# A change to a kernel

A Trainium2 kernel in raw Bass. Each change is traced through the code before it is run; then its result is given, and at the end why.

## The inputs

From the reference program:

~~~python
D_MODEL = 1024
BATCH = 1
SEQ = 512
DEPTH = 1
HEAD_DIM = 64
RWKV_HEADS = 8
RWKV_DIM = RWKV_HEADS * HEAD_DIM
LORA_W = 64
LORA_A = 64
LORA_G = 128
RWKV_COLS = 3 * RWKV_DIM + LORA_W + LORA_A + LORA_G
ATTN_PATTERNS = ((128, 1), (512, 4), (2048, 16))
ATTN_HEADS_PER_GROUP = 4
ATTN_HEADS = ATTN_HEADS_PER_GROUP * len(ATTN_PATTERNS)
ATTN_DIM = ATTN_HEADS * HEAD_DIM
ATTN_COLS = 3 * ATTN_DIM
ATTN_OUT_DIM = ATTN_HEADS_PER_GROUP * HEAD_DIM
ROT_DIM = HEAD_DIM // 4
ROPE_THETA = 500000.0
N_BRANCH = 2
IN_COLS = RWKV_COLS + ATTN_COLS + N_BRANCH * D_MODEL
MOE_GROUPS = 4
EXPERTS_PER_GROUP = 8
N_EXPERTS = MOE_GROUPS * EXPERTS_PER_GROUP
TOP_K_INNER = 2
D_EXPERT = D_MODEL // 2
MOE_BLOCK = 128
NORM_EPS = 1e-6
GN_EPS = 64e-5
DEPTH_2 = 2
CHUNK = 64
N_HEADS_A = 8
N_IDX_HEADS = 8
D_IDX = 64
TOPK_MAX = 256
Q_BLOCK = 128
N_HEADS_B = 8
N_PAST_CHUNKS = 8
BAND = (N_PAST_CHUNKS + 1) * CHUNK
REL_LO = -(CHUNK - 1)
REL_HI = 256
N_REL = REL_HI - REL_LO + 1
EPS = 1e-6
def setup_inputs(seed=0):
    out = dict(first_inputs(seed))
    for name, value in second_inputs(seed + 1).items():
        if name != "x":
            out[name + "_2"] = value
    return out
def setup_inputs(seed=0):
    import zlib
    import numpy as np
    out = dict(_drawn_inputs(seed))
    spreads = {}
    factors = {'gn_w': 2.832,
     'q_norm_g': 8.0,
     'k_norm_g': 8.0,
     'b_merge': 4.344,
     'b_router_group': 4.395,
     'b_router_expert': 3.527,
     'g_mix_2': 8.0,
     'b_in_2': 7.071,
     'qn_a_2': 8.0,
     'kn_a_2': 8.0,
     'qn_b_2': 8.0,
     'kn_b_2': 8.0,
     'rel_bias_2': 8.0,
     'g_ffn_2': 6.74}
    for name, (base, spread) in spreads.items():
        noise = np.random.default_rng([zlib.crc32(name.encode()), seed]).standard_normal(out[name].shape)
        drawn = base * np.exp(spread * noise) if base else spread * noise
        out[name] = jnp.asarray(drawn.astype(out[name].dtype))
    for name, factor in factors.items():
        out[name] = (out[name] * factor).astype(out[name].dtype)
    return out
~~~

## The kernel

This version passes the check below. Parts that the changes do not touch are left out, as marked.

~~~python
from contextlib import ExitStack
import numpy as np
import concourse.bass as bass
from concourse import mybir
F32 = mybir.dt.float32
I32 = mybir.dt.int32
ALU = mybir.AluOpType
ACT = mybir.ActivationFunctionType
AX = mybir.AxisListType.X
NEG = -1e30
SENT = -3e38
EPS = 1e-6
COLS = {}
_n = 0
for _name, _w in [("norm1", 8), ("mup", 14), ("mun", 14), ("wd0", 8), ("ag0", 8), ("kk", 4), ("ka", 4), ("rk", 4),
                  ("bm", 16), ("norm2", 8), ("c", 8),
                  ("bada0", 48), ("gmix0", 8), ("gffn0", 8), ("bg0", 16),
                  ("bada1", 48), ("gmix1", 8), ("gffn1", 8), ("bg1", 16)]:
    COLS[_name] = (_n, _w)
    _n += _w
NCOLS = _n
CONS = {}
_n = 0
for _name, _w in [("ident", 128), ("ones", 128), ("blk", 128), ("ist", 64), ("US", 64), ("LS", 64), ("UI", 64),
                  ("LI", 64), ("DU", 64), ("DL", 64), ("OU", 64), ("OL", 64), ("reset", 512), ("invf", 8),
                  ("chunk", 128), ("before", 128), ("tok", 4)]:
    CONS[_name] = (_n, _w)
    _n += _w
NCONS = _n
def constants():
    c = np.zeros((128, NCONS), np.float32)
    def put(name, v):
        o, w = CONS[name]
        c[:, o:o + w] = v
    p = np.arange(128)[:, None]
    q = np.arange(128)[None, :]
    put("ident", p == q)
    put("ones", 1.0)
    put("blk", (p // 64) == (q // 64))
    r = p % 64
    t = np.arange(64)[None, :]
    same = (r // 16) == (t // 16)
    put("ist", r == t)
    put("US", r < t)
    put("LS", r > t)
    put("UI", r <= t)
    put("LI", r >= t)
    put("DU", (r < t) & same)
    put("DL", (r > t) & same)
    put("OU", (r < t) & ~same)
    put("OL", (r > t) & ~same)
    put("reset", (np.arange(512)[None, :] % 64 != 0) * 1.0)
    half = np.arange(8, dtype=np.float32)
    put("invf", (np.float32(500000.0) ** (-(half * np.float32(2.0 / 16)))).astype(np.float32)[None, :])
    put("chunk", np.where((p < 64) & (q >= 64), NEG, 0.0))
    put("before", p < q)
    put("tok", p + 128 * np.arange(4)[None, :])
    rel = p - (np.arange(896)[None, :] - 384)
    a = np.abs(rel)
    m = [(a <= 64), (a <= 256) & (a % 4 == 0), (a <= 1024) & (a % 16 == 0)]
    toe = np.stack([np.where(x, 0.0, NEG) for x in m], 1).astype(np.float32).reshape(128, 3 * 896)
    return c, toe
class Sem:
    def __init__(self, handle, step):
        self.h, self.step, self.v = handle, step, 0
class Engine:
    def __init__(self, sem):
        self.sem, self.q, self.seen = sem, [], {}
def flat(deps):
    for d in deps:
        if d is None:
            continue
        if isinstance(d, list):
            yield from flat(d)
        else:
            yield d
def wait(eng, deps):
    for sem, v in flat(deps):
        if eng.seen.get(id(sem), 0) < v:
            eng.seen[id(sem)] = v
            eng.q.append(lambda e, s=sem, v=v: e.wait_ge(s.h, v) and None)
def op(eng, fn, *deps):
    wait(eng, deps)
    eng.sem.v += 1
    eng.q.append(lambda e: fn(e).then_inc(eng.sem.h, 1))
    return (eng.sem, eng.sem.v)
def program(nc, T, out, dbg=None):
    ctx = ExitStack()
    sem_n = [0]
    def newsem(step=1):
        sem_n[0] += 1
        return Sem(ctx.enter_context(nc.semaphore(f"s{sem_n[0]}")), step)
    PE, V, A, G, SP = (Engine(newsem()) for _ in range(5))
    TOP = 52000
    arena = ctx.enter_context(nc.sbuf_tensor("arena", [128, TOP], F32))
    psum = ctx.enter_context(nc.psum_tensor("psum", [128, 8, 512], F32))
    pos = [0]
    def al(*shape):
        n = int(np.prod(shape))
        a = arena[:, pos[0]:pos[0] + n]
        pos[0] += n
        assert pos[0] <= TOP, pos[0]
        if len(shape) == 2:
            a = a.rearrange("p (a b) -> p a b", a=shape[0])
        if len(shape) == 3:
            a = a.rearrange("p (a b c) -> p a b c", a=shape[0], b=shape[1])
        return a
    def v(fn, *deps):
        return op(V, fn, (V.sem, V.sem.v), *deps)
    def s(fn, *deps):
        return op(A, fn, (A.sem, A.sem.v), *deps)
    def mm(items, *deps):
        def fn(e):
            for o, l, r, a, b in items:
                i = e.matmul(o, l, r, start=a, stop=b)
            return i
        return op(PE, fn, *deps)
    def tp(items, *deps):
        def fn(e):
            for o, i_ in items:
                i = e.transpose(o, i_, ident)
            return i
        return op(PE, fn, *deps)
    def dma(eng, sem, o, i, *deps):
        wait(eng, deps)
        sem.v += 16
        eng.q.append(lambda e: e.dma_start(o, i).then_inc(sem.h, 16))
        return (sem, sem.v)
    def barrier():
        pts = [(x.sem, x.sem.v) for x in (PE, V, A, G)]
        for x in (PE, V, A, G):
            wait(x, pts)
    free = [None] * 8
    turn = [0]
    held = set()
    def bank():
        while turn[0] % 8 in held:
            turn[0] += 1
        i = turn[0] % 8
        turn[0] += 1
        return i, psum[:, i, :], free[i]
    NW = 3
    ring = al(NW, 4096)
    wsem = [newsem(16) for _ in range(NW)]
    wfree = [None] * NW
    wturn = [0]
    nring = [NW]
    def wload(src, nk, w):
        i = wturn[0] % nring[0]
        wturn[0] += 1
        view = ring[:, i, 0:nk * w].rearrange("p (k n) -> p k n", k=nk)
        t = dma(SP, wsem[i], view, src.rearrange("(k p) n -> p k n", p=128), wfree[i])
        return i, view, t
    cpool = [newsem(16) for _ in range(12)]
    cturn = [0]
    def small(o, i, *deps):
        dma(G, cpool[cturn[0]], o, i, *deps)
    def load_done():
        c = cpool[cturn[0]]
        cturn[0] = (cturn[0] + 1) % len(cpool)
        n = cpool[cturn[0]]
        wait(G, [(n, n.v)])
        return (c, c.v)
    def small1(o, i, *deps):
        small(o, i, *deps)
        return load_done()
    def tt(o, a, b, f, *deps):
        return v(lambda e: e.tensor_tensor(o, a, b, f), *deps)
    def ts(o, a, s1, s2, f1, f2=None, *deps):
        if f2 is None:
            return v(lambda e: e.tensor_scalar(o, a, s1, s2, f1), *deps)
        return v(lambda e: e.tensor_scalar(o, a, s1, s2, f1, f2), *deps)
    def stt(o, a, sc, b, f1, f2, *deps):
        return v(lambda e: e.scalar_tensor_tensor(out=o, in0=a, scalar=sc, in1=b, op0=f1, op1=f2), *deps)
    def act(o, a, f, *deps, **kw):
        return s(lambda e: e.activation(o, a, f, **kw), *deps)
    def red(o, a, f, *deps):
        return v(lambda e: e.tensor_reduce(o, a, AX, f), *deps)
    def cp(o, a, *deps):
        return v(lambda e: e.tensor_copy(o, a), *deps)
    def acp(o, a, *deps):
        return s(lambda e: e.activation(o, a, ACT.Copy), *deps)
    M, AD, SU, MX = ALU.mult, ALU.add, ALU.subtract, ALU.max
    con = al(NCONS)
    colb = al(NCOLS)
    X = al(4, 1024)
    hT = al(8, 512)
    small(con, T["con"])
    small(colb, T["cols"])
    small(X, T["x"][0].rearrange("(t p) d -> p t d", p=128))
    C0 = load_done()
    def K(name, lo=0, hi=None):
        o, w = CONS[name]
        return con[:, o + lo:o + (w if hi is None else hi)]
    def col(name, i):
        return colb[:, COLS[name][0] + i:COLS[name][0] + i + 1]
    ident = K("ident")
    cact = al(8)
    mods = al(96)
    arow = al(512)
    persistent = pos[0]
    def bc(a, n):
        return a.unsqueeze(1).to_broadcast([a.shape[0], n, a.shape[1]])
    def bci(a, w):
        return a.unsqueeze(2).to_broadcast([a.shape[0], a.shape[1], w])
    def rsqrt(o, a, scale, eps, *deps):
        ts(o, a, scale, eps, M, AD, *deps)
        act(o, o, ACT.Sqrt, (V.sem, V.sem.v))
        return v(lambda e: e.reciprocal(o, o), (A.sem, A.sem.v))
    def norm_T(scale, shift, *deps):
        m = pos[0]
        ss = al(4)
        rs = al(4)
        xn = al(4, 1024)
        for t in range(4):
            q = act(xn[:, t, :], X[:, t, :], ACT.Square, *deps, accum_out=ss[:, t:t + 1])
        q = rsqrt(rs, ss, 1.0 / 1024, EPS, q)
        for t in range(4):
            q = ts(xn[:, t, :], X[:, t, :], rs[:, t:t + 1], None, M, None, q)
        for k in range(8):
            i, b, f = bank()
            p = tp([(b[:, t * 128:(t + 1) * 128], xn[:, t, k * 128:(k + 1) * 128]) for t in range(4)], q, f, C0)
            if shift is None:
                free[i] = ts(hT[:, k, :], b, scale(k), None, M, None, p)
            else:
                free[i] = ts(hT[:, k, :], b, scale(k), shift(k), M, AD, p)
        pos[0] = m
        return (V.sem, V.sem.v)
    filler = [None]
    def work(n=1):
        for _ in range(n):
            if filler[0] is not None and next(filler[0], "end") == "end":
                filler[0] = None
    def gemm_T(src, w, evac, *deps):
        nk = src.shape[0] // 128
        sl, W, t = wload(src, nk, w)
        for cb in range(w // 128):
            i, b, f = bank()
            p = mm([(b, W[:, k, cb * 128:(cb + 1) * 128], hT[:, k, :], k == 0, k == nk - 1) for k in range(nk)],
                   t, f, *deps)
            free[i] = evac(cb, b, p)
        wfree[sl] = (PE.sem, PE.sem.v)
    def gemm_N(XT, src, w, evac, *deps, background=0):
        nk = src.shape[0] // 128
        sl, W, t = wload(src, nk, w)
        for tb in range(4):
            i, b, f = bank()
            p = mm([(b[:, 0:w], XT[:, k, tb * 128:(tb + 1) * 128], W[:, k, :], k == 0, k == nk - 1)
                    for k in range(nk)], t, f, *deps)
            free[i] = evac(tb, b[:, 0:w], p)
            work(background)
        wfree[sl] = (PE.sem, PE.sem.v)
    flip = [0]
    def evac_copy(o, b, p):
        flip[0] ^= 1
        return acp(o, b, p) if flip[0] else cp(o, b, p)
    def allpts():
        return [(V.sem, V.sem.v), (A.sem, A.sem.v)]
    def rope_tables(posi):
        cs = al(4, 8)
        sn = al(4, 8)
        m = pos[0]
        pf = al(4)
        ang = al(4, 8)
        k = al(4, 8)
        pi_ = al(4).bitcast(I32)
        small(pi_, posi)
        cp(pf, pi_, load_done())
        tt(ang, bci(pf, 8), bc(K("invf"), 4), M, C0)
        for o, off in ((sn, 0.0), (cs, 1.0)):
            ts(k, ang, float(np.float32(1 / (2 * np.pi))), 12582912.0, M, AD)
            ts(k, k, 12582912.0, None, SU)
            c1 = 6.28125
            c2 = float(np.float32(np.round((2 * np.pi - c1) * 2 ** 20) / 2 ** 20))
            c3 = float(np.float32(2 * np.pi - c1 - c2))
            stt(o, k, -c1, ang, M, AD)
            stt(o, k, -c2, o, M, AD)
            stt(o, k, -c3, o, M, AD)
            if off:
                ts(o, o, float(np.pi / 2), None, AD)
                ts(k, o, float(np.pi), float(-2 * np.pi), ALU.is_gt, M)
                tt(o, o, k, AD)
            ts(o, o, 3.1415925, -3.1415925, ALU.min, MX)
            act(o, o, ACT.Sin, (V.sem, V.sem.v))
            wait(V, [(A.sem, A.sem.v)])
        pos[0] = m
        return cs, sn
    def head_norm(Z, H, g):
# ... lines 289 to 291 left out
        for t in range(4):
            tt(sq, Z[:, t, :], Z[:, t, :], M)
            red(ss[:, t, :], sq.rearrange("p (h d) -> p h d", d=64), AD)
        rsqrt(ss, ss, 1.0 / 64, EPS)
        for t in range(4):
            z = Z[:, t, :].rearrange("p (h d) -> p h d", d=64)
            tt(z, z, bci(ss[:, t, :], 64), M)
            tt(z, z, bc(g, H), M)
        pos[0] = m
    def head_rope(Z, H, cs, sn):
        m = pos[0]
        a, b, c, d = (al(H, 8) for _ in range(4))
        for t in range(4):
            z = Z[:, t, :].rearrange("p (h d) -> p h d", d=64)
            t1, t2 = z[:, :, 0:8], z[:, :, 8:16]
            co, si = bc(cs[:, t, :], H), bc(sn[:, t, :], H)
            tt(a, t1, co, M)
            tt(b, t2, si, M)
            tt(c, t2, co, M)
            tt(d, t1, si, M)
            tt(t1, a, b, SU)
            tt(t2, c, d, AD)
        pos[0] = m
    def transpose_heads(Z, n, OT, *deps):
        for j in range(n):
            i, b, f = bank()
            p = tp([(b[:, t * 128:(t + 1) * 128], Z[:, t, j * 128:(j + 1) * 128]) for t in range(4)], f, C0, *deps)
            free[i] = evac_copy(OT[:, j, :], b, p)
    def transpose_pad(Z, n, OT, *deps):
        z = op(G, lambda e: e.memset(OT, 0.0), *deps)
        for j in range(n):
            i, b, f = bank()
            p = tp([(b[:, t * 128:(t + 1) * 128], Z[:, t, j * 128:(j + 1) * 128]) for t in range(4)], f, C0, *deps)
            q1 = acp(OT[0:64, 2 * j, :], b[0:64, :], p, z)
            q2 = cp(OT[64:128, 2 * j + 1, :], b[64:128, :], p, z)
            free[i] = [q1, q2]
        return [q1, q2]
    def attention(jobs, wmax, *deps):
        m = pos[0]
        NS, NP = 3, 2
        S = al(NS, wmax)
        PT = al(NP, wmax)
        nm = al(NS, 1)
        l = al(NS, 1)
        n_ = len(jobs)
# ... lines 337 to 367 left out
        def out_(n):
            pieces, o, half = jobs[n]
            up = n % NP
            vs = [x for pc in pieces for x in pc[3]]
            nv = len(vs)
            i, b, f = bank()
            p = mm([(b[half, 0:128], vs[j], PT[:, up, j * 128:(j + 1) * 128], j == 0, j == nv - 1)
                    for j in range(nv)], f, ptd[n])
            pv[up] = p
            free[i] = evac_copy(o, b[half, 0:128], p)
# ... lines 378 to 384 left out
        pos[0] = m
    D = dbg or {}
    def tap(name, ap, dst):
        if name in D:
            small(D[name] if dst is None else dst(D[name]), ap, (PE.sem, PE.sem.v), allpts())
            done = load_done()
            for x in (PE, V, A, G):
                wait(x, [done])
    h1 = norm_T(lambda k: col("norm1", k), None, C0)
    cc_ = colb[:, COLS["c"][0]:COLS["c"][0] + 8]
# ... lines 395 to 418 left out
        free[i_m] = cp(mods, bm[:, 0:96], rfree)
# ... lines 420 to 423 left out
    US = al(14, 512)
    m_raw = pos[0]
    U = al(14, 514)
# ... lines 427 to 443 left out
    pos[0] = m_raw
# ... lines 445 to 457 left out
    LD = load_done()
# ... lines 459 to 464 left out
    hp = [slice(0, 64), slice(64, 128)]
    def c3(a):
        return a.rearrange("p (c t) -> p c t", t=64)
    def each(o, l, r, *deps):
        items = []
        for c in range(8):
            cc = slice(c * 64, c * 64 + 64)
            for h in hp:
                rr = r[h, cc] if r.shape[1] == 512 else r[h, :]
                items.append((o[h, cc], l[h, cc], rr, True, True))
        return mm(items, *deps)
    nring[0] = 2
# ... lines 477 to 480 left out
    def prepare(pr, d, kk, t1, Vn, kds, vn_done, out):
        rT, kT = US[:, pr, :], US[:, 4 + pr, :]
        R, W1T, U1, MrbT, MrkT, Bn, Kn, e1 = out
# ... lines 484 to 490 left out
        free[i] = q
# ... lines 492 to 494 left out
        free[i] = q
# ... lines 496 to 502 left out
        q1 = act(e3, cum, ACT.Exp, scale=-1.0)
# ... lines 504 to 527 left out
        US_, UI_, DU_, DL_, OU_ = ("US", "UI", "DU", "DL", "OU") if d == 0 else ("LS", "LI", "DL", "DU", "OL")
        def masked(o, l, r, name):
            i, b, f = bank()
            p = each(b, l, r, f, ready)
            free[i] = tt(c3(o), c3(b), bc(K(name), 8), M, p)
            return i, b, p
# ... lines 534 to 542 left out
        last = free[i] = tt(c3(Lt), c3(b), bc(K(OU_), 8), M, p)
        yield
        R0 = lw
        last = tt(c3(R0), c3(Dt), bc(ist, 8), AD)
        def prod(o, l, r, add=None, *deps):
            nonlocal last
            i, b, f = bank()
            p = each(b, l, r, f, last, *deps)
            if add is None:
                last = free[i] = cp(o, b, p)
            else:
                last = free[i] = tt(o, b, add, AD, p)
# ... lines 555 to 562 left out
    for pr in range(4):
# ... lines 564 to 575 left out
        free[i] = q
# ... lines 577 to 581 left out
        free[i] = vn_done = acp(Vn, b, p)
        G_ = [[al(512) for _ in range(8)] for _ in range(2)]
# ... lines 584 to 589 left out
        pos[0] = m_d
        bon = al(8)
        Y = al(512)
# ... lines 593 to 596 left out
        free[i] = cp(bon, b[:, 0:8], p)
        yb = []
        for d in range(2):
            i, b, f = bank()
            held.add(i)
            yb.append((i, b))
            wait(PE, [f])
        st = [al(2, 64) for _ in range(2)]
        sp_ = [al(64) for _ in range(2)]
        SA = [al(64) for _ in range(2)]
# ... lines 607 to 650 left out
        red(mean, c3(Y), AD)
        ts(mean, mean, 1.0 / 64, None, M)
        tt(c3(Y), c3(Y), bci(mean, 64), SU)
        tt(t1, Y, Y, M)
        q = red(var, c3(t1), AD)
        rsqrt(var, var, 1.0 / 64, 64e-5, q)
        tt(c3(Y), c3(Y), bci(var, 64), M)
        tt(c3(Y), c3(Y), bc(gnw[:, pr, :], 8), M)
        tt(c3(Y), c3(Y), bc(gnb[:, pr, :], 8), AD)
        tt(c3(t1), c3(Vn), bci(bon, 64), M)
        tt(Y, Y, t1, AD)
        i, b, f = bank()
        p = mm([(b[hp[h], c * 64:c * 64 + 64], US[:, 13, c * 64:c * 64 + 64],
                 gup[:, (2 * pr + h) * 64:(2 * pr + h) * 64 + 64], True, True)
                for c in range(8) for h in range(2)], f)
        free[i] = q = tt(Y, Y, b, M, p)
        i, b, f = bank()
        p = each(b, Y, ist, f, q)
        free[i] = cp(yT[:, pr, :], b, p)
        pos[0] = m_pr
    work(1000)
    barrier()
    nring[0] = NW
    wfree[2] = [allpts(), (PE.sem, PE.sem.v)]
    pos[0] = m_rwkv
    small(X, T["x"][0].rearrange("(t p) d -> p t d", p=128))
    xload = load_done()
    tap("yrT", yT, None)
    oT = al(2, 512)
    m_at = pos[0]
# ... lines 681 to 684 left out
    Z = al(4, 1536)
    gq = al(64)
    gk = al(64)
    small(gq, T["q_norm_g"].to_broadcast([128, 64]))
    small(gk, T["k_norm_g"].to_broadcast([128, 64]))
    cs, sn = rope_tables(T["pos1"])
    for n in range(5):
        w = 512 if n < 4 else 256
        def ev(tb, b, p, n=n, w=w):
            if n < 3:
                return evac_copy(Z[:, tb, n * 512:n * 512 + w], b, p)
            return evac_copy(Zv[:, tb, (n - 3) * 512:(n - 3) * 512 + w], b, p)
        gemm_N(hT, w_in[:, 1792 + n * 512:1792 + n * 512 + w], w, ev, h1)
    wait(V, [(A.sem, A.sem.v)])
    for Zh, g in ((Z[:, :, 0:768], gq), (Z[:, :, 768:1536], gk)):
        head_norm(Zh, 12, g)
        head_rope(Zh, 12, cs, sn)
        if g is gq:
            transpose_pad(Zh, 6, qT, (V.sem, V.sem.v))
        else:
            transpose_heads(Zh, 6, kT, (V.sem, V.sem.v))
    barrier()
    pos[0] = m_z
    toe = al(3, 896)
    small(toe, T["toe"].rearrange("p (a b) -> p a b", a=3))
    TL = load_done()
    jobs = []
    for hh in range(4):
        for tb in range(4):
            pieces = []
            qs = None
            for g in range(3):
                hd = g * 4 + hh
                hs = hp[hd % 2]
                lo, hi = (max(tb - 1, 0), min(tb + 2, 4)) if g == 0 else (0, 4)
                def fill(S, b, pt, g=g, tb=tb, lo=lo, hi=hi):
                    off = lo * 128 - 128 * tb + 384
                    return stt(S, b, 0.125, toe[:, g, off:off + (hi - lo) * 128], M, AD, pt, TL)
                pieces.append((qT[:, hd, tb * 128:(tb + 1) * 128], kT[:, hd // 2, lo * 128:hi * 128], fill,
                               [Zv[:, c, hd * 64:hd * 64 + 64] for c in range(lo, hi)]))
            hs = hp[hh % 2]
            jobs.append((pieces, oT[hs, hh // 2, tb * 128:(tb + 1) * 128], hs))
    attention(jobs, 1408)
    barrier()
    pos[0] = m_at
    tap("oT", oT, None)
    def merge(XTa, wa, ga, ba, XTb, wb, gb, bb, wo, post):
        m = pos[0]
        mT = al(8, 512)
        g = al(2, 512)
        na, nb = wa.shape[0] // 128, wb.shape[0] // 128
        for half in range(4):
            cw = slice(half * 256, half * 256 + 256)
            slg, Wg, tg = wload_multi([(ga[:, cw], 8), (gb[:, cw], 8)], 256)
            slw, Ww, tw = wload_multi([(wa[:, cw], na), (wb[:, cw], nb)], 256)
            for cb in range(2):
                d = half * 2 + cb
                cs_ = slice(cb * 128, cb * 128 + 128)
                for n in range(2):
                    i, b, f = bank()
                    p = mm([(b, Wg[n][:, k, cs_], hT[:, k, :], k == 0, k == 7) for k in range(8)], tg, f)
                    q = act(g[:, n, :], b, ACT.Sigmoid, p, (V.sem, V.sem.v), bias=(ba, bb)[n](d))
                    free[i] = q
                    XT, nk = ((XTa, na), (XTb, nb))[n]
                    i, b, f = bank()
                    p = mm([(b, Ww[n][:, k, cs_], XT[:, k, :], k == 0, k == nk - 1) for k in range(nk)], tw, f)
                    if n == 0:
                        free[i] = tt(mT[:, d, :], g[:, 0, :], b, M, p, q)
                    else:
                        free[i] = tt(g[:, 1, :], g[:, 1, :], b, M, p, q)
                        tt(mT[:, d, :], mT[:, d, :], g[:, 1, :], AD)
            wfree[slg] = wfree[slw] = (PE.sem, PE.sem.v)
        q = (V.sem, V.sem.v)
        for n in range(2):
            gemm_N(mT, wo[:, n * 512:(n + 1) * 512], 512, lambda tb, b, p, n=n: post(tb, n, b, p), q)
        barrier()
        pos[0] = m
    def wload_multi(parts, w):
        i = wturn[0] % nring[0]
        wturn[0] += 1
        views, at = [], 0
        for src, nk in parts:
            view = ring[:, i, at:at + nk * w].rearrange("p (k n) -> p k n", k=nk)
            t = dma(SP, wsem[i], view, src.rearrange("(k p) n -> p k n", p=128), wfree[i])
            views.append(view)
            at += nk * w
        return i, views, t
    def add_x(tb, n, b, p):
        xs = X[:, tb, n * 512:(n + 1) * 512]
        return tt(xs, xs, b, AD, p, xload)
    merge(yT, T["w_rwkv_out"][0], w_in[:, 4096:5120], lambda d: col("bm", d),
          oT, T["w_attn_out"][0], w_in[:, 5120:6144], lambda d: col("bm", 8 + d), T["w_out"][0], add_x)
    tap("x1", X, lambda t: t.rearrange("(t p) d -> p t d", p=128))
    pos[0] = persistent
    h2 = norm_T(lambda k: col("norm2", k), None, allpts())
    gate = al(4, 32)
    m_moe = pos[0]
    wr = al(8, 36)
    br = al(36)
    small(wr, T["w_router"].rearrange("(k p) n -> p k n", p=128), h2)
    small(br, T["b_router"].to_broadcast([128, 36]), h2)
    RL = load_done()
    lg = al(4, 36)
    i, b, f = bank()
    p = mm([(b[:, tb * 36:tb * 36 + 36], hT[:, k, tb * 128:(tb + 1) * 128], wr[:, k, :], k == 0, k == 7)
            for tb in range(4) for k in range(8)], f, RL, h2)
    free[i] = tt(lg, b[:, 0:144].rearrange("p (a b) -> p a b", a=4), bc(br, 4), AD, p)
    gl, el = lg[:, :, 0:4], lg[:, :, 4:36]
    mxg = al(4)
    oh = al(4, 4)
    idx = al(4, 4)
    tmp = al(4, 4)
    pg = al(4)
    red(mxg, gl, MX)
    tt(oh, gl, bci(mxg, 4), ALU.is_equal)
    def first(o, n, w, mx, ix):
        tt(n, o, bc(ix, 4), M)
        red(mx, n, MX)
        tt(n, n, bci(mx, w), ALU.is_equal)
        tt(o, o, n, M)
    ix32 = al(32)
    mx1 = al(4)
    mx2 = al(4)
    fm = al(4)
    for j in range(32):
        v(lambda e, j=j: e.memset(ix32[:, j:j + 1], float(32 - j)))
    first(oh, idx, 4, fm, ix32[:, 0:4])
    tt(tmp, gl, bci(mxg, 4), SU)
    q = (V.sem, V.sem.v)
    q = act(tmp, tmp, ACT.Exp, q)
    wait(V, [q])
    red(pg, tmp, AD)
    v(lambda e: e.reciprocal(pg, pg))
    e1 = al(4, 32)
    o1 = al(4, 32)
    o2 = al(4, 32)
    t32 = al(4, 32)
    inv = al(4, 4)
    ts(inv, oh, -1.0, -NEG, AD, M)
    for t in range(4):
        ev4 = e1[:, t, :].rearrange("p (g e) -> p g e", g=4)
        tt(ev4, el[:, t, :].rearrange("p (g e) -> p g e", g=4), bci(oh[:, t, :], 8), M)
        tt(ev4, ev4, bci(inv[:, t, :], 8), AD)
    red(mx1, e1, MX)
    tt(o1, e1, bci(mx1, 32), ALU.is_equal)
    first(o1, t32, 32, fm, ix32)
    stt(e1, o1, 3 * NEG, e1, M, AD)
    red(mx2, e1, MX)
    tt(o2, e1, bci(mx2, 32), ALU.is_equal)
    first(o2, t32, 32, fm, ix32)
    p1 = al(4)
    p2 = al(4)
    q = tt(p2, mx2, mx1, SU)
    q = act(p2, p2, ACT.Exp, q)
    ts(p1, p2, 1.0, None, AD, None, q)
    v(lambda e: e.reciprocal(p1, p1))
    tt(p1, p1, pg, M)
    tt(p2, p2, p1, M)
    tt(o1, o1, bci(p1, 32), M)
    tt(o2, o2, bci(p2, 32), M)
    tt(gate, o1, o2, AD)
    barrier()
    pos[0] = m_moe
    tap("gate", gate, None)
    def ffn_up(aT, n0, Wg, Wu, nb, g, tg, tu, read):
        for j in range(nb):
            js = slice(j * 128, j * 128 + 128)
            ig, bg, fg = bank()
            pg_ = mm([(bg, Wg[:, k, js], hT[:, k, :], k == 0, k == 7) for k in range(8)], tg, fg)
            iu, bu, fu = bank()
            pu_ = mm([(bu, Wu[:, k, js], hT[:, k, :], k == 0, k == 7) for k in range(8)], tu, fu)
            gg = g[:, j % 2, :]
            q = act(gg, bg, ACT.Sigmoid, pg_, silu_free[j % 2])
            free[ig] = tt(gg, gg, bg, M, q)
            free[iu] = tt(aT[:, n0 + j, :], gg, bu, M, pu_, read)
            silu_free[j % 2] = free[iu]
    silu_free = [None, None]
    aT = al(2, 4, 512)
    gs = al(2, 512)
    ard = [None, None]
    for e_ in range(32):
        sg, Wg, tg = wload(T["w_gate"][0, e_], 8, 512)
        su, Wu, tu = wload(T["w_up"][0, e_], 8, 512)
        u = e_ % 2
        ffn_up(aT[:, u], 0, Wg, Wu, 4, gs, tg, tu, ard[u])
        wfree[sg] = wfree[su] = (PE.sem, PE.sem.v)
        q = (V.sem, V.sem.v)
        sd, Wd, td = wload(T["w_down"][0, e_], 4, 1024)
        for tb in range(4):
            for n in range(2):
                i, b, f = bank()
                p = mm([(b, aT[:, u, k, tb * 128:(tb + 1) * 128], Wd[:, k, n * 512:(n + 1) * 512], k == 0, k == 3)
                        for k in range(4)], td, f, q)
                xs = X[:, tb, n * 512:(n + 1) * 512]
                free[i] = stt(xs, b, gate[:, tb, e_:e_ + 1], xs, M, AD, p)
        ard[u] = p
        wfree[sd] = p
    barrier()
    pos[0] = persistent
    tap("x2", X, lambda t: t.rearrange("(t p) d -> p t d", p=128))
    cs, sn = rope_tables(T["pos2"])
    m_l = pos[0]
    for L in range(2):
        pos[0] = m_l
        mod = al(48)
        bo = COLS[f"bada{L}"][0]
        tt(mod, mods[:, L * 48:L * 48 + 48], colb[:, bo:bo + 48], AD)
        scm = al(8)
        scf = al(8)
        for o, at, g in ((scm, 8, "gmix"), (scf, 32, "gffn")):
            go = COLS[f"{g}{L}"][0]
            ts(o, mod[:, at:at + 8], 1.0, None, AD)
            tt(o, o, colb[:, go:go + 8], M)
        hq = norm_T(lambda k: scm[:, k:k + 1], lambda k: mod[:, k:k + 1], allpts())
        w2 = T["w_in_2"][L]
        qiT = al(8, 512)
# ... lines 901 to 915 left out
        gn = al(4, 64)
        for n, nm_ in enumerate(("qn_a_2", "kn_a_2", "qn_b_2", "kn_b_2")):
            small(gn[:, n, :], T[nm_][L:L + 1].to_broadcast([128, 64]), hq)
        load_done()
        ks = al(4, 128)
        chunk = K("chunk")
        sc_ = al(3, 512)
        r_ = al(2, 512)
        m8 = al(8)
        def selection():
            rfree = [None, None]
            rr = 0
            v(lambda e: e.tensor_copy(sel[:, 0, 0:128], chunk))
            for tb in range(1, 4):
                w = (tb + 1) * 128
                acc = sc_[:, tb - 1, 0:w]
                for h in range(8):
                    i, b, f = bank()
                    p = mm([(b[:, 0:w], qiT[:, h, tb * 128:(tb + 1) * 128], kiT[:, 0:w], True, True)], f, ki_done)
                    u = rr % 2
                    rr += 1
                    free[i] = q = act(r_[:, u, 0:w], b[:, 0:w], ACT.Relu, p, rfree[u])
                    wc = wi[:, tb, h:h + 1]
                    if h == 0:
                        rfree[u] = ts(acc, r_[:, u, 0:w], wc, None, M, None, q)
                    else:
                        rfree[u] = stt(acc, r_[:, u, 0:w], wc, acc, M, AD, q)
                    if h % 2:
                        yield
                tt(acc[:, w - 128:w], acc[:, w - 128:w], chunk, AD)
                for _ in range(16):
                    v(lambda e, acc=acc: e.max(m8, acc))
                    v(lambda e, acc=acc: e.match_replace(acc, m8, acc, SENT))
                    yield
                ts(sel[:, tb, 0:w], acc, -2e38, NEG, ALU.is_gt, M)
                yield
        def project(c0, w, dst, background=0):
            bt = small1(br_[:, 0:w], T["b_in_2"][L:L + 1, c0:c0 + w].to_broadcast([128, w]), (V.sem, V.sem.v))
            own = (PE.sem, PE.sem.v)
            def ev(tb, b, p):
                q = tt(dst(tb), b, br_[:, 0:w], AD, p, bt, own, (A.sem, A.sem.v))
                return q
            gemm_N(hT, w2[:, c0:c0 + w], w, ev, hq, background=background)
        def two(Zs, OT):
            for h in range(2):
                q = v(lambda e, h=h: e.tensor_copy(Zk[:, :, 64 * h:64 * h + 64], Zs), (PE.sem, PE.sem.v))
            transpose_heads(Zk, 1, OT.unsqueeze(1), q)
        def done():
            return (V.sem, V.sem.v)
# ... lines 965 to 968 left out
        head_rope(ks[:, :, 0:64], 1, cs, sn)
        ts(wi, ks[:, :, 64:72], float(64 ** -0.5 * 8 ** -0.5), None, M)
        two(ks[:, :, 0:64], kiT)
        ki_done = allpts()
        filler[0] = selection()
        project(0, 512, lambda tb: Zq[:, tb, :], 4)
# ... lines 975 to 977 left out
        project(512, 128, lambda tb: ks[:, tb, :], 1)
        cp(va, ks[:, :, 64:128])
        head_norm(ks[:, :, 0:64], 1, gn[:, 1, :])
        head_rope(ks[:, :, 0:64], 1, cs, sn)
# ... lines 982 to 989 left out
        work(1000)
        barrier()
        pos[0] = m_b
        bias = al(2, 512)
        bt = [None, None]
        bfree = [None, None]
        def load_bias(h):
            bt[h % 2] = small1(bias[:, h % 2, :], T["relb"][L, h], bfree[h % 2])
        load_bias(0)
        load_bias(1)
# ... lines 1000 to 1004 left out
                def fa(S, b, pt, tb=tb, w=w):
                    return stt(S, b, 0.125, sel[:, tb, 0:w], M, AD, pt)
                def fb(S, b, pt, tb=tb, w=w, h=h):
                    if tb == 1 and 1 <= h < 7:
                        load_bias(h + 1)
                    q = stt(S, b, 0.125, bias[:, h % 2, 512 - w:512], M, AD, pt, bt[h % 2])
                    bfree[h % 2] = q
                    tt(S[:, w - 128:w], S[:, w - 128:w], chunk, AD)
                    return q
# ... lines 1014 to 1020 left out
        pos[0] = m_a
        gt = al(2, 1024)
        dg = al(128)
        for n, at in ((0, 16), (1, 40)):
# ... lines 1025 to 1032 left out
        def add_gated(n_):
            def post(tb, n, b, p):
                q = tt(gx, b, gt[:, n_, n * 512:(n + 1) * 512], M, p)
                xs = X[:, tb, n * 512:(n + 1) * 512]
                tt(xs, xs, gx, AD)
                return q
            return post
# ... lines 1040 to 1043 left out
        gs = al(2, 512)
        silu_free[0] = silu_free[1] = None
        for n in range(6):
# ... lines 1047 to 1049 left out
            if n == 0:
                wait(PE, [hq])
            ffn_up(aT2, n * 4, Wg, Wu, w // 128, gs, tg, tu, None)
            wfree[sg] = wfree[su] = (PE.sem, PE.sem.v)
# ... lines 1054 to 1070 left out
    od = dma(G, osem, out[0].rearrange("(t p) d -> p t d", p=128), X, allpts())
    wait(G, [od])
    with ctx:
        block = ctx.enter_context(nc.Block())
        for eng, deco in ((PE, block.tensor), (V, block.vector), (A, block.scalar), (G, block.gpsimd),
                          (SP, block.sync)):
            @deco
            def _(e, eng=eng):
                for fn in eng.q:
                    fn(e)
def kernel(**inputs):
# ... lines 1082 to 1084 left out
    def cols(x):
        return x.reshape(-1, 128).T
# ... lines 1087 to 1108 left out
    T = {k: nc.dram_tensor(f"in_{k}", x.shape, mybir.dt.from_np(x.dtype), kind="ExternalInput").ap()
         for k, x in arrays.items()}
    out = nc.dram_tensor("out_x", (1, 512, 1024), F32, kind="ExternalOutput").ap()
    dbg = {k: nc.dram_tensor(f"dbg_{k}", sh, F32, kind="ExternalOutput").ap() for k, sh in DBG.items()}
# ... lines 1113 to 1115 left out
DBG = {}
~~~

## The check

Each version is built for the chip and then run in the instruction-level simulator with its race detector on. The run must end, and the outputs must be finite and agree with the reference within bounds. A version can fail by a data race, a semaphore race, a deadlock, NaN or inf, wrong values, a read of memory that it has not written, or a refusal by the build. The simulator fills memory that was never written with NaN and refuses most reads of bytes that still belong to an earlier tile. The race detector takes semaphore waits and drains, with what follows from them, as order. Queue order serves between TensorE's matmuls and transposes, except in the row-tile case below; on another engine it does not order a compute instruction's write after an earlier compute instruction's read, whatever the distance. It also counts as data races, when nothing orders them, two engines on one PSUM bank and 32-partition quadrant, reads included; two matmuls from different row tiles of one tiling mode into one bank and quadrant; and two Pool instructions in which different Q7 cores both read or both write the same 16 partitions, the cores being counted from each operand's start partition. A wait on an engine's compute instruction covers its earlier compute instructions. Most reads of SBUF or PSUM bytes last written under another tensor's name are refused, padding included.

## Change 1, to the kernel above

~~~diff
--- before.py
+++ after.py
@@ -9,6 +9,8 @@
 AX = mybir.AxisListType.X
 NEG = -1e30
 SENT = -3e38
+SLOTS = 64
+LIMIT = SLOTS
 EPS = 1e-6
 COLS = {}
 _n = 0
@@ -23,7 +25,7 @@
 _n = 0
 for _name, _w in [("ident", 128), ("ones", 128), ("blk", 128), ("ist", 64), ("US", 64), ("LS", 64), ("UI", 64),
                   ("LI", 64), ("DU", 64), ("DL", 64), ("OU", 64), ("OL", 64), ("reset", 512), ("invf", 8),
-                  ("chunk", 128), ("before", 128), ("tok", 4)]:
+                  ("chunk", 128), ("before", 128), ("tok", 4), ("iota", 64)]:
     CONS[_name] = (_n, _w)
     _n += _w
 NCONS = _n
@@ -54,6 +56,7 @@
     put("invf", (np.float32(500000.0) ** (-(half * np.float32(2.0 / 16)))).astype(np.float32)[None, :])
     put("chunk", np.where((p < 64) & (q >= 64), NEG, 0.0))
     put("before", p < q)
+    put("iota", np.arange(64)[None, :])
     put("tok", p + 128 * np.arange(4)[None, :])
     rel = p - (np.arange(896)[None, :] - 384)
     a = np.abs(rel)
@@ -82,7 +85,7 @@
 def op(eng, fn, *deps):
     wait(eng, deps)
     eng.sem.v += 1
-    eng.q.append(lambda e: fn(e).then_inc(eng.sem.h, 1))
+    eng.q.append(lambda e, sem=eng.sem: fn(e).then_inc(sem.h, 1))
     return (eng.sem, eng.sem.v)
 def program(nc, T, out, dbg=None):
     ctx = ExitStack()
@@ -141,6 +144,7 @@
         return i, psum[:, i, :], free[i]
     NW = 3
     ring = al(NW, 4096)
+    slots = [ring[:, n, :] for n in range(NW)]
     wsem = [newsem(16) for _ in range(NW)]
     wfree = [None] * NW
     wturn = [0]
@@ -148,7 +152,7 @@
     def wload(src, nk, w):
         i = wturn[0] % nring[0]
         wturn[0] += 1
-        view = ring[:, i, 0:nk * w].rearrange("p (k n) -> p k n", k=nk)
+        view = slots[i][:, 0:nk * w].rearrange("p (k n) -> p k n", k=nk)
         t = dma(SP, wsem[i], view, src.rearrange("(k p) n -> p k n", p=128), wfree[i])
         return i, view, t
     cpool = [newsem(16) for _ in range(12)]
@@ -207,11 +211,12 @@
         ts(o, a, scale, eps, M, AD, *deps)
         act(o, o, ACT.Sqrt, (V.sem, V.sem.v))
         return v(lambda e: e.reciprocal(o, o), (A.sem, A.sem.v))
-    def norm_T(scale, shift, *deps):
+    def norm_T(scale, shift, *deps, save=None):
         m = pos[0]
+        xn = al(4, 1024)
+        m_x = pos[0]
         ss = al(4)
         rs = al(4)
-        xn = al(4, 1024)
         for t in range(4):
             q = act(xn[:, t, :], X[:, t, :], ACT.Square, *deps, accum_out=ss[:, t:t + 1])
         q = rsqrt(rs, ss, 1.0 / 1024, EPS, q)
@@ -224,6 +229,9 @@
                 free[i] = ts(hT[:, k, :], b, scale(k), None, M, None, p)
             else:
                 free[i] = ts(hT[:, k, :], b, scale(k), shift(k), M, AD, p)
+        if save is not None:
+            pos[0] = m_x
+            return (V.sem, V.sem.v), small1(save.rearrange("(t p) d -> p t d", p=128), xn, q)
         pos[0] = m
         return (V.sem, V.sem.v)
     filler = [None]
@@ -764,7 +772,7 @@
         wturn[0] += 1
         views, at = [], 0
         for src, nk in parts:
-            view = ring[:, i, at:at + nk * w].rearrange("p (k n) -> p k n", k=nk)
+            view = slots[i][:, at:at + nk * w].rearrange("p (k n) -> p k n", k=nk)
             t = dma(SP, wsem[i], view, src.rearrange("(k p) n -> p k n", p=128), wfree[i])
             views.append(view)
             at += nk * w
@@ -776,9 +784,15 @@
           oT, T["w_attn_out"][0], w_in[:, 5120:6144], lambda d: col("bm", 8 + d), T["w_out"][0], add_x)
     tap("x1", X, lambda t: t.rearrange("(t p) d -> p t d", p=128))
     pos[0] = persistent
-    h2 = norm_T(lambda k: col("norm2", k), None, allpts())
-    gate = al(4, 32)
+    rows = nc.dram_tensor("h_rows", [512, 1024], F32).ap()
+    yrows = nc.dram_tensor("y_rows", [32 * SLOTS, 1024], F32).ap()
+    gk = al(2, 4)
+    over = al(4, 32)
+    crow = al(8).bitcast(I32).rearrange("p (a b) -> p a b", a=2)
+    srow = al(16).bitcast(I32)
+    flag = al(1).bitcast(I32)
     m_moe = pos[0]
+    h2, saved = norm_T(lambda k: col("norm2", k), None, allpts(), save=rows)
     wr = al(8, 36)
     br = al(36)
     small(wr, T["w_router"].rearrange("(k p) n -> p k n", p=128), h2)
@@ -806,14 +820,11 @@
     mx1 = al(4)
     mx2 = al(4)
     fm = al(4)
-    for j in range(32):
-        v(lambda e, j=j: e.memset(ix32[:, j:j + 1], float(32 - j)))
+    ts(ix32, K("iota", 0, 32), -1.0, 32.0, M, AD)
     first(oh, idx, 4, fm, ix32[:, 0:4])
-    tt(tmp, gl, bci(mxg, 4), SU)
-    q = (V.sem, V.sem.v)
+    q = tt(tmp, gl, bci(mxg, 4), SU)
     q = act(tmp, tmp, ACT.Exp, q)
-    wait(V, [q])
-    red(pg, tmp, AD)
+    red(pg, tmp, AD, q)
     v(lambda e: e.reciprocal(pg, pg))
     e1 = al(4, 32)
     o1 = al(4, 32)
@@ -840,12 +851,165 @@
     v(lambda e: e.reciprocal(p1, p1))
     tt(p1, p1, pg, M)
     tt(p2, p2, p1, M)
+    ohs = al(4, 32)
+    rank = al(4, 32)
+    under = al(4, 32)
+    base = al(32)
+    t2_ = al(4, 32)
+    q = tt(ohs, o1, o2, AD)
+    i, b, f = bank()
+    p = mm([(b[:, tb * 32:tb * 32 + 32], K("before") if t == tb else K("ones"), ohs[:, t, :], t == 0, t == tb)
+            for tb in range(4) for t in range(tb + 1)], f, q)
+    free[i] = cp(rank, b[:, 0:128].rearrange("p (a b) -> p a b", a=4), p)
+    ts(under, rank, float(LIMIT), None, ALU.is_lt)
+    ts(base, ix32, -float(SLOTS), 32.0 * SLOTS, M, AD)
+    tt(t2_, rank, bc(base, 4), AD)
+    vk = al(4)
+    pk = al(4)
+    for n, (o, pn) in enumerate(((o1, p1), (o2, p2))):
+        tt(t32, o, under, M)
+        red(vk, t32, AD)
+        tt(t32, t32, t2_, M)
+        red(pk, t32, AD)
+        cp(crow[:, n, :], pk)
+        tt(gk[:, n, :], pn, vk, M)
     tt(o1, o1, bci(p1, 32), M)
     tt(o2, o2, bci(p2, 32), M)
-    tt(gate, o1, o2, AD)
+    tt(over, o1, o2, AD)
+    ts(under, under, -1.0, 1.0, M, AD)
+    tt(over, over, under, M)
+    tt(t32, ohs, under, M)
+    fl = al(1)
+    q = red(fl, t32.rearrange("p a b -> p (a b)"), AD)
+    i, b, f = bank()
+    p = mm([(b[:, 0:1], K("ones"), fl, True, True)], f, q)
+    free[i] = flagged = cp(flag, b[:, 0:1], p)
+    Sel = al(4, 32 * SLOTS)
+    tt(rank, rank, ohs, M)
+    ts(ohs, ohs, -1.0, 1e4, AD, M)
+    tt(rank, rank, ohs, AD)
+    for tb in range(4):
+        q = tt(Sel[:, tb, :].rearrange("p (e c) -> p e c", e=32), bc(K("iota"), 32), bci(rank[:, tb, :], SLOTS),
+               ALU.is_equal)
+    i, b, f = bank()
+    p = mm([(b[:, j:j + 1], Sel[:, tb, j * 128:(j + 1) * 128], K("tok")[:, tb:tb + 1], tb == 0, tb == 3)
+            for j in range(16) for tb in range(4)], f, q)
+    free[i] = cp(srow, b[:, 0:16], p)
+    routed = (V.sem, V.sem.v)
     barrier()
     pos[0] = m_moe
-    tap("gate", gate, None)
+    XT = al(2, 8, 128)
+    gg = al(2, 512)
+    aa = al(2, 512)
+    aT = al(2, 4, 128)
+    NX = 5
+    extra = al(NX, 4096)
+    hflat = hT.rearrange("p a b -> p (a b)")
+    Gt = [hflat[:, n * 1024:(n + 1) * 1024] for n in range(2)]
+    Yt = [hflat[:, 2048 + n * 1024:3072 + n * 1024] for n in range(2)]
+    slots += [extra[:, n, :] for n in range(NX)]
+    wsem += [newsem(16) for _ in range(NX)]
+    wfree += [[(PE.sem, PE.sem.v), allpts(), saved]] * NX
+    nring[0] = NW + NX
+    gsem = [newsem(16) for _ in range(2)]
+    ysem = [newsem(16) for _ in range(2)]
+    gfree = [None, None]
+    yfree = [None, None]
+    n2 = colb[:, COLS["norm2"][0]:COLS["norm2"][0] + 8]
+    def gather(sem, o, src, ix, *deps):
+        wait(G, deps)
+        sem.v += 16
+        G.q.append(lambda e: e.indirect_dma_start(out=o, out_offset=None, in_=src,
+                                                  in_offset=bass.IndirectOffsetOnAxis(ap=ix, axis=0))
+                   .then_inc(sem.h, 16))
+        return (sem, sem.v)
+    xt_done = [None] * 16
+    a_done = [None] * 16
+    wts = {}
+    def expert_in(j):
+        u = j % 2
+        g = gather(gsem[u], Gt[u], rows, srow[:, j:j + 1], gfree[u], saved, routed)
+        for half in range(2):
+            i, b, f = bank()
+            p = tp([(b[:, n * 128:(n + 1) * 128], Gt[u][:, (4 * half + n) * 128:(4 * half + n + 1) * 128])
+                    for n in range(4)], f, g)
+            free[i] = tt(XT[:, u, 4 * half:4 * half + 4, :], b.rearrange("p (a b) -> p a b", a=4),
+                         bci(n2[:, 4 * half:4 * half + 4], 128), M, p)
+        gfree[u] = p
+        xt_done[j] = free[i]
+    def expert_up(j):
+        u = j % 2
+        wts[j] = [wload(T[nm][0, 2 * j + n], nk, w) for nm, nk, w in (("w_gate", 8, 512), ("w_up", 8, 512),
+                                                                      ("w_down", 4, 1024)) for n in range(2)]
+        bs = []
+        for n in range(2):
+            i, b, f = bank()
+            w2_ = wts[j][2 * n:2 * n + 2]
+            p = mm([(b[hp[h], :], XT[:, u, k, hp[h]], w2_[h][1][:, k, :], k == 0, k == 7)
+                    for k in range(8) for h in range(2)], f, xt_done[j], w2_[0][2], w2_[1][2])
+            for h in range(2):
+                wfree[w2_[h][0]] = p
+            bs.append((i, b, p))
+        q = act(gg[:, u, :], bs[0][1], ACT.Sigmoid, bs[0][2], a_done[j - 2] if j > 1 else None)
+        free[bs[0][0]] = tt(gg[:, u, :], gg[:, u, :], bs[0][1], M, q)
+        free[bs[1][0]] = q = tt(aa[:, u, :], gg[:, u, :], bs[1][1], M, bs[1][2])
+        a_done[j] = q
+    def expert_down(j):
+        u = j % 2
+        i, b, f = bank()
+        p = tp([(b[:, n * 128:(n + 1) * 128], aa[:, u, n * 128:(n + 1) * 128]) for n in range(4)], f, a_done[j])
+        free[i] = q = acp(aT[:, u], b.rearrange("p (a b) -> p a b", a=4), p)
+        wd = wts[j][4:6]
+        i0, b0, f0 = bank()
+        i1, b1, f1 = bank()
+        p = mm([(bb[hp[h], :], aT[:, u, k, hp[h]], wd[h][1][:, k, n * 512:(n + 1) * 512], k == 0, k == 3)
+                for k in range(4) for n, bb in ((0, b0), (1, b1)) for h in range(2)], f0, f1, q, wd[0][2], wd[1][2])
+        for h in range(2):
+            wfree[wd[h][0]] = p
+        free[i0] = q0 = cp(Yt[u][:, 0:512], b0, p, yfree[u])
+        free[i1] = q1 = acp(Yt[u][:, 512:1024], b1, p, yfree[u])
+        yfree[u] = dma(A, ysem[u], yrows[j * 128:(j + 1) * 128, :], Yt[u], q0, q1)
+    expert_in(0)
+    for j in range(17):
+        if j < 16:
+            expert_up(j)
+        if j < 15:
+            expert_in(j + 1)
+        if j:
+            expert_down(j - 1)
+    last = (PE.sem, PE.sem.v)
+    csem = newsem(16)
+    for n in range(2):
+        for tb in range(4):
+            R = extra[:, n, tb * 1024:(tb + 1) * 1024]
+            csem = newsem(16)
+            g = gather(csem, R, yrows, crow[:, n, tb:tb + 1], yfree[0], yfree[1], last)
+            stt(X[:, tb, :], R, gk[:, n, tb:tb + 1], X[:, tb, :], M, AD, g)
+    nring[0] = NW
+    barrier()
+    engines = (PE, V, A, G, SP)
+    before = ([x.sem for x in engines], [dict(x.seen) for x in engines], list(free), list(wfree), list(wsem))
+    entry = [(x.sem, x.sem.v) for x in engines]
+    for x in engines:
+        wait(x, [flagged] + (entry[0:4] if x is SP else []))
+        x.sem = newsem()
+        def enter(e, x=x):
+            x.cond = e.If(e.value_load(flag[0:1, 0:1], min_val=0, max_val=1024) > 0)
+            x.cond.__enter__()
+        x.q.append(enter)
+    for n in range(NW):
+        wsem[n] = newsem(16)
+        wfree[n] = None
+    bsem = newsem(16)
+    xn = extra.rearrange("p a b -> p (a b)")[:, 0:4096].rearrange("p (a b) -> p a b", a=4)
+    aF = extra.rearrange("p a b -> p (a b)")[:, 4096:8192].rearrange("p (u a b) -> p u a b", u=2, a=4)
+    gs = extra.rearrange("p a b -> p (a b)")[:, 8192:9216].rearrange("p (a b) -> p a b", a=2)
+    g = dma(G, bsem, xn, rows.rearrange("(t p) d -> p t d", p=128))
+    for k in range(8):
+        i, b, f = bank()
+        p = tp([(b[:, t * 128:(t + 1) * 128], xn[:, t, k * 128:(k + 1) * 128]) for t in range(4)], g, f)
+        free[i] = ts(hT[:, k, :], b, col("norm2", k), None, M, None, p)
+    h_all = free[i]
     def ffn_up(aT, n0, Wg, Wu, nb, g, tg, tu, read):
         for j in range(nb):
             js = slice(j * 128, j * 128 + 128)
@@ -859,27 +1023,32 @@
             free[iu] = tt(aT[:, n0 + j, :], gg, bu, M, pu_, read)
             silu_free[j % 2] = free[iu]
     silu_free = [None, None]
-    aT = al(2, 4, 512)
-    gs = al(2, 512)
+    wait(PE, [h_all])
     ard = [None, None]
     for e_ in range(32):
         sg, Wg, tg = wload(T["w_gate"][0, e_], 8, 512)
         su, Wu, tu = wload(T["w_up"][0, e_], 8, 512)
         u = e_ % 2
-        ffn_up(aT[:, u], 0, Wg, Wu, 4, gs, tg, tu, ard[u])
+        ffn_up(aF[:, u], 0, Wg, Wu, 4, gs, tg, tu, ard[u])
         wfree[sg] = wfree[su] = (PE.sem, PE.sem.v)
         q = (V.sem, V.sem.v)
         sd, Wd, td = wload(T["w_down"][0, e_], 4, 1024)
         for tb in range(4):
             for n in range(2):
                 i, b, f = bank()
-                p = mm([(b, aT[:, u, k, tb * 128:(tb + 1) * 128], Wd[:, k, n * 512:(n + 1) * 512], k == 0, k == 3)
+                p = mm([(b, aF[:, u, k, tb * 128:(tb + 1) * 128], Wd[:, k, n * 512:(n + 1) * 512], k == 0, k == 3)
                         for k in range(4)], td, f, q)
                 xs = X[:, tb, n * 512:(n + 1) * 512]
-                free[i] = stt(xs, b, gate[:, tb, e_:e_ + 1], xs, M, AD, p)
+                free[i] = stt(xs, b, over[:, tb, e_:e_ + 1], xs, M, AD, p)
         ard[u] = p
         wfree[sd] = p
-    barrier()
+    ends = [(x.sem, x.sem.v) for x in (PE, V, A)]
+    for x in engines:
+        wait(x, ends)
+        x.q.append(lambda e, x=x: x.cond.__exit__(None, None, None) and None)
+    for x, sem, seen in zip(engines, before[0], before[1]):
+        x.sem, x.seen = sem, seen
+    free[:], wfree[:], wsem[:] = before[2], before[3], before[4]
     pos[0] = persistent
     tap("x2", X, lambda t: t.rearrange("(t p) d -> p t d", p=128))
     cs, sn = rope_tables(T["pos2"])
~~~

### Trace

1. Hunks, in order.
- `SLOTS`, `LIMIT` = 64; `iota` adds 64 words to `con`.
- `op` binds the semaphore at trace time.
- `slots` replaces `ring[:, i]` in `wload` and `wload_multi`.
- `norm_T`: `xn` before `ss`, `rs`; `save` copies `xn` to DRAM.
- New DRAM `rows`, `yrows`; SBUF `gk`, `over`, `crow`, `srow`, `flag` from `persistent`.
- `ix32` from `iota`; the Exp wait moves into `red`.
- Routing: `rank`, `Sel`, three PSUM matmul groups.
- Sparse experts: 8 weight slots, `gsem`, `ysem`, `csem`, `Gt`/`Yt` inside `hT`.
- A dense fallback under a per-engine `If` on `flag`, with fresh semaphores.
- The closing `barrier()` becomes `ends` waits inside the `If`.

2. Space, in words. `ring` 12288, `con` 1804, `colb` 256, `X` and `hT` 8192, `cact`/`mods`/`arow` 616: `persistent` = 23156. The new buffers take 8+128+8+16+1 = 161, so `m_moe` = 23317. `XT` 2048, `gg`, `aa`, `aT` 1024 each and `extra` 20480 end at 48917, under 52000. The RWKV and attention peaks are in lines left out.

3. `norm_T` with `save`. `wr` now lands on `ss`/`rs`; its DMA waits `h2`, a VectorE point that follows the reciprocal's wait on ScalarE. The save DMA waits `q`, the last `ts` into `xn`. `XT`, `gg`, `aa` later cover `xn`: can they be written during the save? Every such write follows a transpose that waits `g`, and the gather waits `saved`. Closed by that wait.

4. Routing values. `K("before")[p,q]` = p<q as `lhsT` counts earlier tokens in the block; `ones` adds earlier blocks. Groups tb = 0..3 run one after another in disjoint columns. The Trainium skill, PSUM — Partial Sum Buffer, states that a start flag clears written-bits and not data, so finished groups keep their sums. `base` = −64·(32−e)+2048 = 64e, so `crow` = 64e+rank ≤ 2047. Unchosen entries of `rank` become −1e4 and match no `iota`. Column block j of `Sel` holds experts 2j and 2j+1; an empty slot gives `srow` 0, a written row. An overflowing token gets `crow` 0 and `gk` 0 against a finite row. Indices agree throughout.

5. Weight slots, load number mod 8. Trip j loads gate at 6j, 6j+1, up at 6j+2, 6j+3, down at 6j+4, 6j+5. Gate of j reuses down of j−2; `expert_down(j-2)` is traced in trip j−1, so `wfree` is already set. Up of j reuses gate of j−1, down of j reuses up of j−1. Trip 2: loads 12..17 take offsets 4,5,6,7,0,1, all released. Trip 15: loads 90, 91 wait on `expert_down(13)`, which needs only loads before 90. No cycle forms. First use of `extra` waits PE, `allpts()` and `saved`, which covers `wr` and `Sel` beneath it.

6. Double buffers.
- `Gt[u]`: gather waits `gfree[u]`; the first waits `routed`, which follows PE's router read of `hT`.
- `XT[u]`: the `tt` waits transposes queued after `expert_up(j-1)`'s matmuls.
- `gg[u]`: `a_done[j - 2]`.
- `aa[u]`: waits `bs[1][2]`, later on PE than the transposes of `expert_down(j-2)`.
- `aT[u]`: waits `p`, later than the previous down matmul.
- `Yt[u]`: both copies wait `yfree[u]`; `ysem[u]` steps 16..128 with one DMA in flight.
Bank `bs[0]` is read by ScalarE, then by VectorE after `q`. `b0` and `b1` are separate banks for the two engines. The halves `hp[h]` are column tiles in different quadrants. No gap here.

7. Combine gathers wait `yfree[0]`, `yfree[1]` (128 each, all 2048 rows written) and `last`, which frees `extra[:, 0:2]`. Each has its own `csem`. The `stt` chain is ordered by VectorE's self-wait.

8. The `If`. All five engines wait `flagged`, then run `e.value_load(flag[0:1, 0:1], ...)`. The Trainium skill does not say whether `e.If` and `value_load` build on every engine, so no finding rests on it. SP also waits `entry[0:4]`, on either path; taken: `hT` is rebuilt from `rows`, and every engine waits `ends`. Afterwards the semaphores, `seen`, `free`, `wfree` and `wsem` are restored, and `silu_free` is reset to `None` before its next use, so no wait names a semaphore of the skipped body. The branch needs an expert with over 64 of 1024 assignments; the mean is 32. The base scale of the router biases is not printed; a skip is the likelier case.

9. The removed barrier. With the branch skipped, the last barrier before layer 0 is the `barrier()` ahead of the `value_load`s. Offsets from `persistent`: `gk` 0–7, `over` 8–135, `crow` 136–143, `srow` 144–159, `flag` 160. After `pos[0] = persistent`: `cs`, `sn` 0–63, `pi_` 132–135, so `rope_tables` misses `flag`. Then `m_l` = 64: `mod` 64–111, `scm` 112–119, `scf` 120–127, and `norm_T` puts `xn` at 128–4223. Word 160 is `xn[:, 0, 32]`.

10. Who orders the reads of `flag` before that write? The write is `act(xn[:, t, :], X[:, t, :], ACT.Square, *deps, ...)` with `deps` = `allpts()`, VectorE and ScalarE only.
- VectorE and ScalarE: later instructions of theirs increment semaphores that the Square waits on.
- GpSimd: `small(pi_, posi)` comes after its load, and VectorE waits `load_done()`, so a chain exists.
- PE: its next instruction is the transpose in `norm_T`, which waits for `xn`. No PE increment falls between its `value_load` and the Square.
- SP: it increments nothing until the next `wload`, whose semaphore only PE waits on, later.
The Trainium skill, Trainium Architecture — The Big Picture, states that engines synchronize only through semaphores. PE's and SP's reads of word 160 and ScalarE's write to it are therefore unordered on every schedule where the branch is skipped. With the branch taken, `ends` includes PE, and PE has waited on SP's DMAs, so the pair is ordered.

11. Later uses. `gk`, `crow` and `srow` are last read by `stt` and by gathers that completed before the barrier. `X` enters layer 0 behind `allpts()`.

12. Weighing. Steps 3 to 8 close. One fault stands: the write-after-read on `flag` between the PE and SP loads and the Square of layer 0's `norm_T`. It depends on no expert overflowing and on the load counting as an SBUF read. A build refusal of the `If` form would come earlier but is not shown by any printed line. The forecast is a data race on `flag`, with a pass as the main alternative if the fallback branch is taken.

Verdict before the run: it fails with a data race (chance of passing: 36 in 100).

### Result

The version failed with a data race.

~~~text
RaceCondition: Single-core race (core 0)
WRITE(arena) without proper synchronization with prior op READ(arena) which is SP_sequencer instruction #156, but this WRITE is only synchronized with SP_sequencer instructions through #153.
Prior Instruction I-26474 :  SP TensorLoad wait:S[s4]>=1 out=[R[SP_tmp_load_arena_26473]] in=[dt.int32@arena_set+23316:[[52000, 1], [1, 1]]] 
Current Instruction I-24357 : ACT Activation wait:S[s2]>=1060 out=[dt.float32@arena_set+23284:[[52000, 128], [1, 1024]], dt.float32@arena_set+27380:[[52000, 128], [1, 1]]] in=[dt.float32@arena_set+14348:[[52000, 128], [1, 1024]], 0, 1, 0] func=ActivationFunctionType.Square  update:S[s3]++1
~~~

## Trying a fix

Steps 9 and 10 found this. Word 23316 is 23156 + 160, `flag`, read by SP's `value_load`; the Square writes `xn` from 23284, 32 words below. Allocating `flag` before `persistent = pos[0]` keeps it unreused, covering PE's load too.

~~~diff
--- before.py
+++ after.py
@@ -203,4 +203,5 @@
     mods = al(96)
     arow = al(512)
+    flag = al(1).bitcast(I32)
     persistent = pos[0]
     def bc(a, n):
@@ -791,5 +792,4 @@
     crow = al(8).bitcast(I32).rearrange("p (a b) -> p a b", a=2)
     srow = al(16).bitcast(I32)
-    flag = al(1).bitcast(I32)
     m_moe = pos[0]
     h2, saved = norm_T(lambda k: col("norm2", k), None, allpts(), save=rows)
~~~

`persistent` becomes 23157 and `flag` sits at 23156, below every later reset of `pos[0]`, so only `cp(flag, ...)` writes it and no later write can race with the five loads. `m_moe` stays 23317. Buffers allocated between, and the RWKV, attention and layer peaks, move up one word; an assertion at 52000 would need a peak with no spare word. A later fault that the stop concealed is the larger risk. Chance of passing: 87 in 100.

The patched version passed the check.

The run confirms that a word below `persistent` closes the race and that the one-word shift still fits under 52000. The patch cures the fault: the loads keep their order and the word is no longer reused, so no overlap and no part of the change is given up. The fallback body's results are not shown to have been exercised, and the patched version was not run on a chip.

## Why change 1 failed

The check's rule decides: a write after another engine's read needs a chain of semaphore waits or drains. The Trainium skill, Trainium Architecture — The Big Picture, states that engines synchronize only through semaphores. Before the change, in the printed lines, SP only issued DMAs into the arena, and their users waited on the DMA semaphores; `barrier()` and `allpts()`, which leave SP out, were then enough.

A chip is exposed as well (not run): a late load would read a squared input instead of the count, and SP could enter the branch alone. `rope_tables` runs in between; the margin was not measured.

The trace in hindsight. One detail of step 5 is false: `wr` lies at `m_moe`+4096 to +4383, beneath `aT`, while `extra` starts at `m_moe`+5120 and covers `Sel` but not `wr`. The `barrier()` ahead of `pos[0] = m_moe` orders that reuse, so the verdict is not affected. Steps 9 and 10 decided it. PE's load, also named in step 10, is not reported by the message; the patched version protects it with the same move.

The results settle two doubts of steps 8 and 12: the `If` form with `value_load` builds, and the load counts as an SBUF read. Step 8's skip of the branch was a guess from unprinted bias scales; the message fits it without stating it. Step 2 left the RWKV and attention peaks to omitted lines; the patched version shows that they leave room for one more word.

To carry over. When a change adds a `value_load` on every engine from a word in a bump-allocated arena, compute what lands on that word after the next allocator reset. Where something does, check that each loading engine other than the next writer, SP and PE included, signals after its load something that the next writer waits on, directly or through other engines, on every path, the one where the branch is skipped included. A word that is never reused needs no such order.
